# A change to a kernel

A Trainium2 kernel in Tile. Each change is traced through the code before it is run; then its result is given, and at the end why.

## The inputs

From the reference program:

~~~python
D_MODEL = 1024
BATCH = 1
SEQ = 256
DEPTH = 2
N_MEM = 256
POOL_WIDTH = 256
POOL_GROUPS = 4
POOL_GROUP_DIM = POOL_WIDTH // POOL_GROUPS
POOL_WINDOWS = (2, 4, 8, 16)
DA_HEADS = 4
DA_HEAD_DIM = 64
DA_V_DIM = 2 * DA_HEAD_DIM
DA_WIDTH = DA_HEADS * DA_V_DIM
CA_HEADS = 4
CA_HEAD_DIM = 64
CA_WIDTH = CA_HEADS * CA_HEAD_DIM
IN_SPLITS = (POOL_WIDTH, POOL_WIDTH + DA_WIDTH, POOL_WIDTH + 2 * DA_WIDTH, POOL_WIDTH + 3 * DA_WIDTH)
IN_WIDTH = POOL_WIDTH + 3 * DA_WIDTH + CA_WIDTH
N_BRANCH = 3
D_FF = 2816
ROPE_THETA = 500000.0
ROPE_DIM = DA_HEAD_DIM // 4
Q_BLOCK = 128
NORM_EPS = 1e-6
LAMBDA_STD = 0.1
kernel_name = "hybrid_pool_diffattn_memxattn_macaron_encoder"
_drawn_inputs = setup_inputs
def setup_inputs(seed: int = 0) -> dict:
    key = jax.random.key(seed)
    ks = jax.random.split(key, 32)
    f32 = jnp.float32
    def nrm(k, shape, fan_in):
        return jax.random.normal(k, shape, f32) * (fan_in ** -0.5)
    def gain(k, shape):
        return 1.0 + 0.05 * jax.random.normal(k, shape, f32)
    L, D = DEPTH, D_MODEL
    return {
        "x": jax.random.normal(ks[0], (BATCH, SEQ, D), f32),
        "mem": jax.random.normal(ks[1], (BATCH, N_MEM, D), f32),
        "positions": jnp.broadcast_to(jnp.arange(SEQ, dtype=jnp.int32), (BATCH, SEQ)),
        "ffn1_pre_g": gain(ks[2], (L, D)),
        "ffn1_w_up": nrm(ks[3], (L, D, 2 * D_FF), D),
        "ffn1_w_down": nrm(ks[4], (L, D_FF, D), D_FF),
        "ffn1_post_g": gain(ks[5], (L, D)),
        "mix_pre_g": gain(ks[6], (L, D)),
        "w_in": nrm(ks[7], (L, D, IN_WIDTH), D),
        "pool_w": nrm(ks[8], (L, POOL_GROUPS, POOL_GROUP_DIM, POOL_GROUP_DIM), POOL_GROUP_DIM),
        "pool_scale": gain(ks[9], (L, POOL_WIDTH)),
        "da_lambda_q1": LAMBDA_STD * jax.random.normal(ks[10], (L, DA_HEAD_DIM), f32),
        "da_lambda_k1": LAMBDA_STD * jax.random.normal(ks[11], (L, DA_HEAD_DIM), f32),
        "da_lambda_q2": LAMBDA_STD * jax.random.normal(ks[12], (L, DA_HEAD_DIM), f32),
        "da_lambda_k2": LAMBDA_STD * jax.random.normal(ks[13], (L, DA_HEAD_DIM), f32),
        "da_subln_g": gain(ks[14], (L, DA_V_DIM)),
        "mem_norm_g": gain(ks[15], (L, D)),
        "w_mem_kv": nrm(ks[16], (L, D, 2 * CA_WIDTH), D),
        "w_gate": nrm(ks[17], (L, D, N_BRANCH * D), D),
        "b_gate": 0.01 * jax.random.normal(ks[18], (L, N_BRANCH * D), f32),
        "w_br_pool": nrm(ks[19], (L, POOL_WIDTH, D), POOL_WIDTH),
        "w_br_da": nrm(ks[20], (L, DA_WIDTH, D), DA_WIDTH),
        "w_br_ca": nrm(ks[21], (L, CA_WIDTH, D), CA_WIDTH),
        "w_out": nrm(ks[22], (L, D, D), D),
        "mix_post_g": gain(ks[23], (L, D)),
        "ffn2_pre_g": gain(ks[24], (L, D)),
        "ffn2_w_up": nrm(ks[25], (L, D, 2 * D_FF), D),
        "ffn2_w_down": nrm(ks[26], (L, D_FF, D), D_FF),
        "ffn2_post_g": gain(ks[27], (L, D)),
    }
def setup_inputs(seed=0):
    import zlib
    import numpy as np
    out = dict(_drawn_inputs(seed))
    spreads = {}
    factors = {}
    for name, (base, spread) in spreads.items():
        noise = np.random.default_rng([zlib.crc32(name.encode()), seed]).standard_normal(out[name].shape)
        drawn = base * np.exp(spread * noise) if base else spread * noise
        out[name] = __import__('jax').numpy.asarray(drawn.astype(out[name].dtype))
    for name, factor in factors.items():
        out[name] = (out[name] * factor).astype(out[name].dtype)
    return out
~~~

## The kernel

This version passes the check below.

~~~python
import math
from contextlib import ExitStack
import concourse.bass as bass
import concourse.tile as tile
from concourse import mybir
from concourse.masks import make_identity
from concourse._compat import with_exitstack
F32 = mybir.dt.float32
F32R = mybir.dt.float32r
BF16 = mybir.dt.bfloat16
I32 = mybir.dt.int32
AF = mybir.ActivationFunctionType
ALU = mybir.AluOpType
AX = mybir.AxisListType
P = 128
D = 1024
KT = D // P
S = 256
DEPTH = 2
D_FF = 2816
NUP = D_FF // P
NPR = NUP // 2
EPS = 1e-6
MAGIC = 12582912.0
TURN = 6.283185
HEADS = 4
QSCALE = 64 ** -0.5
WARM = 11
FINE = 5
T_DOWN = 26
T_UP = 36
T_ROPE = 13
T_SC = (242, 336)
PLAN = [[(t[0], int(t[1:])) for t in plan.split()] for plan in (
    "u2 d0 u3 d1 u4 d2 u5 d3 u6 d4 u7 d5 u8 d6 u9 d7 u10",
    "s0 d0 u3 d1 u4 d2 g5 d3 d4 u7 d5 u8 d6 u9 d7 u10",
)]
T_KT = (200, 222)
T_DA = (186, 210, 278, 302)
T_PV = (193, 218, 285, 310)
T_LN = (232, 324)
T_CA = (372, 396)
T_CAV = (391, 402)
N_CST = 2 * S + 16 + 80
@with_exitstack
def encoder_kernel(ctx, tc, x_d, xt_d, mem_d, memt_d, pos_d, w_d, gains_d, cols_d, lamv_d, poolw_d, cst_d, out_d):
    nc = tc.nc
    PSUM = bass.MemoryType.PSUM
    const = ctx.enter_context(tc.tile_pool(name="const", bufs=1))
    rawp = ctx.enter_context(tc.tile_pool(name="rawp", bufs=5))
    wts = ctx.enter_context(tc.tile_pool(name="wts", bufs=5))
    xts = ctx.enter_context(tc.tile_pool(name="xts", bufs=2))
    hids = ctx.enter_context(tc.tile_pool(name="hids", bufs=12))
    s4 = ctx.enter_context(tc.tile_pool(name="s4", bufs=2))
    s2 = ctx.enter_context(tc.tile_pool(name="s2", bufs=8))
    gbp = ctx.enter_context(tc.tile_pool(name="gbp", bufs=2))
    small = ctx.enter_context(tc.tile_pool(name="small", bufs=8))
    accp = ctx.enter_context(tc.tile_pool(name="accp", bufs=4, space=PSUM))
    mmp = ctx.enter_context(tc.tile_pool(name="mmp", bufs=2, space=PSUM))
    def acc_bank():
        return accp.tile([P, 512], F32, name="acc")
    def ma_bank():
        return mmp.tile([P, 512], F32, name="ma")
    def mb_bank():
        return mmp.tile([P, 512], F32, name="mb")
    def t2(shape=(P, 512), dt=F32):
        return s2.tile(list(shape), dt, name="s2")
    def sm(n):
        return small.tile([P, n], F32, name="sm")
    x = [const.tile([P, D], F32, name=f"x{c}") for c in range(2)]
    def load_x(c):
        for b in range(2):
            fs = slice(b * 512, (b + 1) * 512)
            nc.sync.dma_start(out=x[c][:, fs], in_=x_d[c * P:(c + 1) * P, fs])
    def gain(row):
        g = gbp.tile([P, D], F32, name="gain")
        nc.sync.dma_start(out=g, in_=gains_d[row].partition_broadcast(P))
        return g
    nxt = [0, 0]
    first_low, first_high = [], []
    raws = []
    fine = [0]
    def load_unit(parts=1):
        raw = rawp.tile([P, 2048], F32, name="raw")
        n = 2048 // parts
        for i in range(parts):
            nc.sync.dma_start(out=raw[:, i * n:(i + 1) * n], in_=w_d[nxt[0]][:, i * n:(i + 1) * n])
        nxt[0] += 1
        raws.append(raw)
    def next_raw():
        if not raws:
            load_unit()
        return raws.pop(0)
    def split_unit(raw, parts):
        h = wts.tile([P, 2048], F32R, name="wh")
        l = wts.tile([P, 2048], F32R, name="wl")
        n = 2048 // parts
        for s in range(parts):
            cs = slice(s * n, (s + 1) * n)
            high = nc.scalar.copy(out=h[:, cs], in_=raw[:, cs])
            low = nc.vector.tensor_tensor(out=l[:, cs], in0=raw[:, cs], in1=h.bitcast(F32)[:, cs], op=ALU.subtract)
            if nxt[1] < 2:
                first_low.append(low)
                first_high.append(high)
        nxt[1] += 1
        return h, l
    def next_unit():
        parts = 4 if fine[0] > 0 else 2
        fine[0] -= 1
        return split_unit(next_raw(), parts)
    mhalf = const.tile([P, 4], F32, name="mhalf")
    nc.gpsimd.memset(mhalf, -0.5)
    ident = const.tile([P, P], F32, name="ident")
    make_identity(nc, ident)
    def issue_after(late, early):
        for i in late:
            tc.add_manual_dep(i.ins, early.ins.name, mybir.DependencyInfo(mybir.DependencyClass.NoSync, mybir.DependencyReason.DATA),
                              reason="issue order")
    def in_order(ins):
        for early, late in zip(ins, ins[1:]):
            issue_after([late], early)
    def rsqrt(v, n, r=None):
        r = sm(n) if r is None else r
        nc.gpsimd.tensor_tensor(out=r, in0=v, in1=mhalf[:, :n], op=ALU.pow)
        return r
    def rstd_of(halves, fold=1.0, between=None, into=None, listed=False):
        s, sq = sm(2), []
        for i, h in enumerate(halves):
            junk = small.tile([P, 512], BF16, name="junk", bufs=2)
            sq.append(nc.scalar.activation(out=junk, in_=h, func=AF.Square, scale=fold / 32.0, accum_out=s[:, i:i + 1]))
        v = sm(1)
        var = nc.vector.tensor_scalar(out=v, in0=s[:, 0:1], scalar1=s[:, 1:2], scalar2=fold * fold * EPS, op0=ALU.add, op1=ALU.add)
        if between:
            between(var)
        r = rsqrt(v, 1, into)
        return (var, sq) if listed else r
    def split(ps, h, l):
        high = nc.scalar.copy(out=h, in_=ps)
        return high, nc.vector.tensor_tensor(out=l, in0=ps, in1=h.bitcast(F32), op=ALU.subtract)
    def halves(t):
        return [t[:, 0:512], t[:, 512:1024]]
    def xt_pair():
        t = xts.tile([P, 2, 2, KT, P], F32R, name="xhl")
        return t[:, 0], t[:, 1], t.rearrange("p s c k t -> p (s c) k t")
    def gained_split(out, src, col):
        high = nc.scalar.activation(out=out[0], in_=src, func=AF.Copy, scale=col)
        return high, nc.vector.scalar_tensor_tensor(out=out[1], in0=src, scalar=col, in1=out[0].bitcast(F32), op0=ALU.mult, op1=ALU.subtract)
    def load_tokens(c, b):
        t = hids.tile([P, 4, P], F32, name="hid")
        nc.sync.dma_start(out=t, in_=xt_d[c][:, b * 512:(b + 1) * 512].rearrange("p (k t) -> p k t", t=P))
        return t
    def first_tokens(c, b, t, xx):
        cols = [3 * DEPTH + 4 * b + k for k in range(4)]
        return [gained_split((xx[0][:, c, 4 * b + k, :], xx[1][:, c, 4 * b + k, :]), t[:, k, :], colt[:, cols[k]:cols[k] + 1]) for k in range(4)]
    def pre_norm(c, src, g, xx, keep):
        xh, xl, _ = xx
        xn = s4.tile([P, D], F32, name="s4")
        def gained(var):
            for b in range(2):
                fs = slice(b * 512, (b + 1) * 512)
                issue_after([nc.vector.tensor_tensor(out=xn[:, fs], in0=src[b], in1=g[:, fs], op=ALU.mult)], var)
        r = rstd_of(src, 1.0, gained)
        for b in range(2):
            fs = slice(b * 512, (b + 1) * 512)
            nc.vector.tensor_scalar(out=xn[:, fs], in0=xn[:, fs], scalar1=r, scalar2=None, op0=ALU.mult)
        def turn():
            tps = []
            for b in range(2):
                ps = mb_bank()
                for k in range(4):
                    i = 4 * b + k
                    tps.append(nc.tensor.transpose(out=ps[:, k * P:(k + 1) * P], in_=xn[:, i * P:(i + 1) * P], identity=ident))
                pv = ps.rearrange("p (k t) -> p k t", t=P)
                split(pv, xh[:, c, b * 4:b * 4 + 4, :], xl[:, c, b * 4:b * 4 + 4, :])
                if keep is not None:
                    keep[c, b] = t2()
                    nc.scalar.copy(out=keep[c, b], in_=ps)
            return tps
        return turn
    def post_norm(c, banks, g, half_step):
        ts = [t2(), t2()]
        def gained(var):
            for b in range(2):
                nc.vector.tensor_tensor(out=ts[b], in0=banks[b], in1=g[:, b * 512:(b + 1) * 512], op=ALU.mult)
        r = rstd_of(banks, 2.0 if half_step else 1.0, gained)
        for b in range(2):
            fs = slice(b * 512, (b + 1) * 512)
            nc.vector.scalar_tensor_tensor(out=x[c][:, fs], in0=ts[b], scalar=r, in1=x[c][:, fs], op0=ALU.mult, op1=ALU.add)
    def mm3(out, pairs, first=True, last=True):
        n = 3 * len(pairs)
        done = []
        i = 0
        for (ah, al), (bh, bl) in pairs:
            for lhsT, rhs in ((ah, bh), (ah, bl), (al, bh)):
                done.append(nc.tensor.matmul(out=out, lhsT=lhsT, rhs=rhs, start=(first and i == 0), stop=(last and i == n - 1)))
                i += 1
        return done
    def kview(w):
        return w[0].rearrange("p (k m) -> p k m", k=KT), w[1].rearrange("p (k m) -> p k m", k=KT)
    def form_a(out, w, ms, xx):
        wh, wl = kview(w)
        return mm3(out, [((wh[:, k, ms], wl[:, k, ms]), (xx[0][:, :, k, :], xx[1][:, :, k, :])) for k in range(KT)])
    def form_a2(out, w, ms, xx):
        wh, wl = kview(w)
        full, low = out, out[:, 0:S]
        for k in range(KT):
            todo = [(full, wh, xx[2][:, :, k, :]), (low, wl, xx[2][:, 0:2, k, :])]
            if k == KT - 1:
                todo.reverse()
            for o, ww, rhs in todo:
                nc.tensor.matmul(out=o, lhsT=ww[:, k, ms], rhs=rhs, start=(k == 0 and o is full), stop=(k == KT - 1 and o is full))
    def form_b(out, w, c, xx):
        wh, wl = kview(w)
        return mm3(out, [((xx[0][:, c, k, :], xx[1][:, c, k, :]), (wh[:, k, :], wl[:, k, :])) for k in range(KT)])
    def half_b(w, i, c, xx):
        wh, wl = (t.rearrange("p (k m) -> p k m", k=4) for t in w)
        return [((xx[0][:, c, 4 * i + k, :], xx[1][:, c, 4 * i + k, :]), (wh[:, k, :], wl[:, k, :])) for k in range(4)]
    def form_b2(out, lo, hi, c, xx):
        return mm3(out, half_b(lo, 0, c, xx) + half_b(hi, 1, c, xx))
    def rows_chunk(c, banks, todo, lhs_of, first, last):
        done = []
        for b in range(2):
            fs = slice(b * 512, (b + 1) * 512)
            for (w, kk) in todo:
                wh = w[0].rearrange("p (k m) -> p k m", k=2)
                wl = w[1].rearrange("p (k m) -> p k m", k=2)
                for k in range(2):
                    ah, al = lhs_of(c, kk, k)
                    for i, (a, ww) in enumerate(((ah, wh), (ah, wl), (al, wh))):
                        done.append(nc.tensor.matmul(
                            out=banks[b], lhsT=a, rhs=ww[:, k, fs],
                            start=(kk == first and k == 0 and i == 0),
                            stop=(kk == last and k == 1 and i == 2),
                        ))
        return done
    def tail(banks, todo, lhs_of, first, last, g_post, half_step, finish, between):
        for c in range(2):
            if banks[c] is None:
                banks[c] = [acc_bank(), acc_bank()]
            done = rows_chunk(c, banks[c], todo, lhs_of, first, last)
            if c == 0:
                between()
            if c == 1 and tps:
                issue_after(tps, done[T_DOWN])
            post_norm(c, banks[c], g_post, half_step)
            tps = finish(c)
        return tps
    def ffn(i, xx, late, kept, g_post, finish, ahead, raw_rstd=None):
        fine[0] = FINE
        hid = {}
        acc = [[None, None], [None, None]]
        def lhs_of(c, kk, k):
            return hid[kk][0][:, c, k, :], hid[kk][1][:, c, k, :]
        pending = []
        def flush(leave=0):
            while len(pending) > leave:
                pending.pop(0)()
        def down(p):
            w = next_unit()
            if p == 0:
                for c in range(2):
                    acc[c] = [acc_bank(), acc_bank()]
            for c in range(2):
                rows_chunk(c, acc[c], [(w, p)], lhs_of, 0, NPR - 1)
                flush(1 - c)
        def turned(hn, c, ps):
            def turn():
                tp = mb_bank()
                n = 2 * len(ps)
                for u in range(n):
                    nc.tensor.transpose(out=tp[:, u * P:(u + 1) * P], in_=hn[:, u * P:(u + 1) * P], identity=ident)
                for j, p in enumerate(ps):
                    if p not in hid:
                        hid[p] = (hids.tile([P, 2, 2, P], F32R, name="hid"), hids.tile([P, 2, 2, P], F32R, name="hid"))
                    tv = tp[:, j * S:(j + 1) * S].rearrange("p (u t) -> p u t", u=2)
                    split(tv, hid[p][0][:, c], hid[p][1][:, c])
            pending.append(turn)
        def swiglu(p, c, ps):
            sg, hn = t2((P, S)), t2((P, S))
            if raw_rstd:
                nc.scalar.activation(out=sg, in_=ps[:, 0:S], func=AF.Silu, scale=raw_rstd[c])
                nc.vector.scalar_tensor_tensor(out=hn, in0=ps[:, S:2 * S], scalar=raw_rstd[c], in1=sg, op0=ALU.mult, op1=ALU.mult)
            else:
                nc.scalar.activation(out=sg, in_=ps[:, 0:S], func=AF.Silu)
                nc.vector.tensor_tensor(out=hn, in0=ps[:, S:2 * S], in1=sg, op=ALU.mult)
            turned(hn, c, [p])
        def up(p, c, ws, bank=ma_bank):
            ps = bank()
            now = form_b2(ps, ws[0], ws[1], c, xx)
            flush()
            swiglu(p, c, ps)
            return now
        def up_both(p):
            ws = (next_unit(), next_unit())
            for c in range(2):
                up(p, c, ws)
        def product(out, at, w, first=True, last=True):
            wv = [t.rearrange("p (k m) -> p k m", k=4) for t in w]
            return mm3(out, [(at(k), (wv[0][:, k, :], wv[1][:, k, :])) for k in range(4)], first, last)
        def tokens(c, b):
            return lambda k: (xx[0][:, c, 4 * b + k, :], xx[1][:, c, 4 * b + k, :])
        def add(out, a, b):
            nc.vector.tensor_tensor(out=out, in0=a, in1=b, op=ALU.add)
        if kept:
            sums = xts.tile([P, 2, 4 * 4, P], F32R, name="xhl")
            def summed(j):
                return lambda k: (sums[:, 0, 4 * j + k, :], sums[:, 1, 4 * j + k, :])
        def token_sums():
            a11, a12, a21, a22 = (kept[c, b] for c in range(2) for b in range(2))
            s1 = t2()
            nc.vector.tensor_tensor(out=s1, in0=a22, in1=a21, op=ALU.subtract)
            nc.vector.tensor_tensor(out=a21, in0=a11, in1=a21, op=ALU.subtract)
            nc.vector.scalar_tensor_tensor(out=a11, in0=s1, scalar=-1.0, in1=a11, op0=ALU.mult, op1=ALU.subtract)
            nc.vector.scalar_tensor_tensor(out=a12, in0=a11, scalar=-1.0, in1=a12, op0=ALU.mult, op1=ALU.subtract)
            for j, t in enumerate((s1, a11, a21, a12)):
                split(t.rearrange("p (k t) -> p k t", t=P), sums[:, 0, 4 * j:4 * j + 4, :], sums[:, 1, 4 * j:4 * j + 4, :])
        def group(p, start):
            def turn(c, value, gate):
                nc.scalar.activation(out=gate, in_=gate, func=AF.Silu)
                nc.vector.scalar_tensor_tensor(out=value, in0=value, scalar=-1.0, in1=gate, op0=ALU.mult, op1=ALU.mult)
                turned(value, c, [p, p + 1])
            if start:
                ws = (next_unit(), next_unit())
                done = up(p, 0, ws, acc_bank)
                w11, w21 = next_raw(), next_raw()
                a, e = ma_bank(), ma_bank()
                done += product(a, tokens(0, 0), split_unit(w11, 2))
                done += product(e, tokens(0, 1), split_unit(w21, 2))
                issue_after(late, done[T_UP])
                s, g0 = t2(), t2()
                nc.scalar.copy(out=s, in_=a)
                add(g0, s, e)
                up(p, 1, ws, acc_bank)
                p += 1
                token_sums()
                w12, w22 = next_raw(), next_raw()
            else:
                w11, w12, w22, w21 = (next_raw() for _ in range(4))
                a = ma_bank()
                product(a, tokens(0, 0), split_unit(w11, 2))
                flush()
                s = t2()
                nc.scalar.copy(out=s, in_=a)
            add(w11, w11, w12)
            d = mb_bank()
            product(d, summed(0), split_unit(w11, 2))
            flush()
            add(w11, w11, w22)
            add(w12, w12, w22)
            b = mb_bank()
            product(b, summed(1), split_unit(w11, 2))
            u2, u3 = t2(), t2()
            add(u2, s, b)
            c = ma_bank()
            product(c, summed(2), split_unit(w12, 2))
            add(u3, u2, c)
            add(u2, u2, d)
            if not start:
                e, g0 = ma_bank(), s
                product(e, tokens(0, 1), split_unit(w21, 2))
                add(g0, s, e)
            v1 = t2()
            add(v1, u3, d)
            add(w21, w21, w11)
            g = ma_bank()
            if start:
                product(g, tokens(1, 1), split_unit(w21, 2))
                add(u3, u3, g)
                turn(1, v1, u3)
            f = mb_bank()
            product(f, summed(3), split_unit(w22, 2))
            add(u2, u2, f)
            turn(0, u2, g0)
            if not start:
                product(g, tokens(1, 1), split_unit(w21, 2))
                add(u3, u3, g)
                turn(1, v1, u3)
        def up_first(p, ws):
            banks = [ma_bank(), ma_bank()]
            for j, w in enumerate(ws):
                for c in range(2):
                    mm3(banks[c], half_b(w, j, c, xx), j == 0, j == 1)
            for c in range(2):
                swiglu(p, c, banks[c])
        if raw_rstd:
            ws = [(next_unit(), next_unit())]
            hs, ls = first_high, first_low
            (ha, la), (hb, lb), (hc, lc), (hd, ld) = (zip(*late[c, b]) for b in range(2) for c in range(2))
            in_order([*ha, *hs[0:4], *hb, *hc, hs[4], hs[5], *hd, *hs[6:8]])
            in_order([*la, *ls[0:4], *lb, *lc, ls[4], ls[5], *ld, *ls[6:8]])
            ws.append((next_unit(), next_unit()))
            for c in range(2):
                rstd_of(halves(x[c]), 1.0, None, raw_rstd[c])
            up_first(0, ws[0])
            for c in range(2):
                up(1, c, ws[1], acc_bank)
        for n, (what, p) in enumerate(PLAN[bool(kept)]):
            if what == "d":
                down(p)
            elif what == "u":
                up_both(p)
            else:
                group(p, what == "s")
            if not kept and n == 5:
                ahead()
        if kept:
            ahead()
        todo = [(next_unit(), p) for p in range(NPR - 3, NPR)]
        return tail(acc, todo, lhs_of, 0, NPR - 1, g_post, True, finish, flush)
    cst = const.tile([P, N_CST], F32, name="cst")
    colt = const.tile([P, DEPTH * 3 + KT + DEPTH * KT], F32, name="colt")
    rst = const.tile([P, 2], F32, name="rst")
    rmem = const.tile([P, 2], F32, name="rmem")
    lamt = const.tile([P, DEPTH * 2], F32, name="lamt")
    lams = const.tile([P, DEPTH * 2], F32, name="lams")
    lamc = const.tile([P, DEPTH], F32, name="lamc")
    gsub = const.tile([P, DEPTH], F32, name="gsub")
    csd = const.tile([P, 2, 16], F32, name="csd")
    snd = const.tile([P, 2, 16], F32, name="snd")
    lam_init = [0.8 - 0.6 * math.exp(-0.3 * l) for l in range(DEPTH)]
    def setup():
        nc.sync.dma_start(out=cst, in_=cst_d)
        lv = t2((P, DEPTH, 2, 2, 64))
        nc.sync.dma_start(out=lv.rearrange("p l i j d -> p (l i j d)"), in_=lamv_d.partition_broadcast(P))
        pos_i = const.tile([P, 2], I32, name="pos_i")
        nc.sync.dma_start(out=pos_i, in_=pos_d)
        prod = t2((P, DEPTH, 2, 64))
        nc.vector.tensor_tensor(out=prod, in0=lv[:, :, :, 0, :], in1=lv[:, :, :, 1, :], op=ALU.mult)
        nc.vector.reduce_sum(out=lams, in_=prod.rearrange("p l i d -> p (l i) d"), axis=AX.X)
        pf = sm(2)
        nc.vector.tensor_copy(out=pf, in_=pos_i)
        inv = cst[:, 2 * S:2 * S + 16].rearrange("p (c f) -> p c f", c=2)
        rc = cst[:, 2 * S + 16:2 * S + 96].rearrange("p (j n) -> p j n", j=5)
        ang = t2((P, 2, 8))
        nc.vector.tensor_tensor(out=ang, in0=inv, in1=pf.unsqueeze(2).broadcast_to([P, 2, 8]), op=ALU.mult)
        angf = ang.rearrange("p c f -> p (c f)")
        pieces = t2((P, 3, 16))
        pb = const.tile([P, 2, 16], BF16, name="pb")
        for i in range(2):
            nc.vector.tensor_copy(out=pb[:, i, :], in_=angf)
            nc.vector.tensor_copy(out=pieces[:, i, :], in_=pb[:, i, :])
            nc.vector.tensor_tensor(out=angf, in0=angf, in1=pieces[:, i, :], op=ALU.subtract)
        nc.vector.tensor_copy(out=pieces[:, 2, :], in_=angf)
        pr = t2((P, 3, 5, 16))
        for i in range(3):
            nc.vector.tensor_tensor(out=pr[:, i], in0=rc, in1=pieces[:, i, :].unsqueeze(1).broadcast_to([P, 5, 16]), op=ALU.mult)
        prf = pr.rearrange("p i j n -> p (i j n)")
        tmp = t2((P, 240))
        def fract(t, tm):
            nc.vector.tensor_scalar(out=tm, in0=t, scalar1=MAGIC, scalar2=None, op0=ALU.add)
            nc.vector.tensor_scalar(out=tm, in0=tm, scalar1=-MAGIC, scalar2=None, op0=ALU.add)
            nc.vector.tensor_tensor(out=t, in0=t, in1=tm, op=ALU.subtract)
        fract(prf, tmp)
        turns = const.tile([P, 32], F32, name="turns")
        nc.vector.reduce_sum(out=turns[:, 0:16], in_=pr.rearrange("p i j n -> p n (i j)"), axis=AX.X)
        fract(turns[:, 0:16], tmp[:, 0:16])
        nc.vector.tensor_scalar(out=turns[:, 16:32], in0=turns[:, 0:16], scalar1=0.25, scalar2=None, op0=ALU.add)
        fract(turns[:, 16:32], tmp[:, 16:32])
        tv = turns.rearrange("p (z c f) -> p z c f", z=2, c=2)
        nc.scalar.activation(out=snd[:, :, 8:16], in_=tv[:, 0], func=AF.Sin, scale=TURN)
        nc.scalar.activation(out=snd[:, :, 0:8], in_=tv[:, 0], func=AF.Sin, scale=-TURN)
        nc.scalar.activation(out=csd[:, :, 0:8], in_=tv[:, 1], func=AF.Sin, scale=TURN)
        nc.vector.tensor_copy(out=csd[:, :, 8:16], in_=csd[:, :, 0:8])
    def preload(func, after):
        t = sm(1)
        i = nc.scalar.activation(out=t, in_=mhalf[:, 0:1], func=func)
        if after is not None:
            issue_after([i], after)
        return i
    def softmax_exp(banks, z):
        mx = sm(4)
        for m, b in enumerate(banks):
            nc.vector.reduce_max(out=mx[:, 2 * m:2 * m + 2], in_=b.rearrange("p (h k) -> p h k", h=2), axis=AX.X)
        nm = sm(4)
        nc.vector.tensor_scalar(out=nm, in0=mx, scalar1=-QSCALE, scalar2=None, op0=ALU.mult)
        es = []
        for m, b in enumerate(banks):
            e = t2((P, 2, S))
            for hh in range(2):
                i = 2 * m + hh
                last_exp[0] = nc.scalar.activation(out=e[:, hh, :], in_=b[:, hh * S:(hh + 1) * S], func=AF.Exp,
                                                   scale=QSCALE, bias=nm[:, i:i + 1], accum_out=z[:, i:i + 1])
            es.append(e)
        return es
    last_exp = [None]
    def lambdas():
        nc.scalar.activation(out=lamt, in_=lams, func=AF.Exp)
        for l in range(DEPTH):
            nc.vector.tensor_scalar(out=lamc[:, l:l + 1], in0=lamt[:, 2 * l:2 * l + 1], scalar1=lamt[:, 2 * l + 1:2 * l + 2],
                                    scalar2=lam_init[l], op0=ALU.subtract, op1=ALU.add)
            g = nc.vector.tensor_scalar(out=gsub[:, l:l + 1], in0=colt[:, l * 3 + 2:l * 3 + 3], scalar1=1.0 - lam_init[l], scalar2=None, op0=ALU.mult)
            issue_after([g], first_low[3])
        nc.vector.tensor_scalar(out=lamc, in0=lamc, scalar1=-1.0, scalar2=None, op0=ALU.mult)
    def transposed(a, ins):
        tp = mb_bank()
        for hh in range(2):
            for kt in range(2):
                i = hh * 2 + kt
                ins.append(nc.tensor.transpose(out=tp[:, i * P:(i + 1) * P], in_=a[:, hh, kt * P:(kt + 1) * P], identity=ident))
        at = t2((P, 2, 2, P))
        nc.scalar.copy(out=at.rearrange("p h k q -> p (h k q)"), in_=tp)
        return at
    def mem_scale():
        for c in range(2):
            m = []
            for b in range(2):
                t = hids.tile([P, 512], F32, name="hid")
                nc.sync.dma_start(out=t, in_=mem_d[c * P:(c + 1) * P, b * 512:(b + 1) * 512])
                m.append(t)
            rstd_of(m, 1.0, None, rmem[:, c:c + 1])
    def mem_gain(l):
        mm = xt_pair()
        for b in range(4):
            t = hids.tile([P, 2, 2, P], F32, name="hid")
            nc.sync.dma_start(out=t, in_=memt_d[:, b * 512:(b + 1) * 512].rearrange("p (k c t) -> p k c t", k=2, c=2))
            for i in range(2):
                k = 2 * b + i
                col = 3 * DEPTH + KT + KT * l + k
                gained_split((mm[0][:, :, k, :], mm[1][:, :, k, :]), t[:, i], colt[:, col:col + 1])
        return mm
    def mix(l, xx, late, mm, finish):
        fine[0] = FINE
        if l == 0:
            lambdas()
        colb = l * 3
        qkT = wts.tile([P, 2, 2, HEADS, P], F32, name="wh")
        qT, kT = qkT[:, 0], qkT[:, 1]
        kv = wts.tile([P, 2048], F32, name="wl")
        v = kv[:, 0:1024].rearrange("p (c m) -> p c m", c=2)
        qc = kv[:, 1024:1536].rearrange("p (t s) -> p t s", t=2)
        kc = kv[:, 1536:2048].rearrange("p (t s) -> p t s", t=2)
        held = rawp.tile([P, 2048], F32, name="raw")
        vc, up, pooled, pw = (held[:, a:b].rearrange("p (t s) -> p t s", t=2) for a, b in ((0, 512), (512, 1056), (1056, 1568), (1568, 1824)))
        nc.sync.dma_start(out=pw, in_=poolw_d[l])
        ws = [next_unit() for _ in range(4)]
        done, wait = [], []
        for c in range(2):
            qk = s4.tile([P, D], F32, name="s4")
            for p in range(2):
                ps = ma_bank()
                now = form_b2(ps, ws[2 * p], ws[2 * p + 1], c, xx)
                done += now
                if c == 0 and p == 1:
                    issue_after(late, done[T_UP])
                issue_after(wait, now[T_ROPE])
                wait = []
                nc.scalar.copy(out=qk[:, p * 512:(p + 1) * 512], in_=ps)
            g = qk.rearrange("p (g d) -> p g d", d=64)
            a = t2((P, 16, 16))
            b = t2((P, 16, 16))
            nc.vector.tensor_tensor(out=a, in0=g[:, :, 0:16], in1=csd[:, c, :].unsqueeze(1).broadcast_to([P, 16, 16]), op=ALU.mult)
            nc.vector.tensor_tensor(out=b[:, :, 0:8], in0=g[:, :, 8:16], in1=snd[:, c, 0:8].unsqueeze(1).broadcast_to([P, 16, 8]), op=ALU.mult)
            nc.vector.tensor_tensor(out=b[:, :, 8:16], in0=g[:, :, 0:8], in1=snd[:, c, 8:16].unsqueeze(1).broadcast_to([P, 16, 8]), op=ALU.mult)
            nc.vector.tensor_tensor(out=g[:, :, 0:16], in0=a, in1=b, op=ALU.add)
            for dst, off in ((qT, 0), (kT, 512)):
                tp = mb_bank()
                for h in range(HEADS):
                    wait.append(nc.tensor.transpose(out=tp[:, h * P:(h + 1) * P], in_=qk[:, off + h * P:off + (h + 1) * P], identity=ident))
                nc.scalar.copy(out=dst[:, c], in_=tp.rearrange("p (h t) -> p h t", h=HEADS))
        ws = [next_unit() for _ in range(2)]
        fill, placed = [], []
        def place(at):
            placed.append((at, []))
            return placed[-1][1]
        for c in range(2):
            ps = ma_bank()
            now = form_b2(ps, ws[0], ws[1], c, xx)
            fill += now
            issue_after(wait, now[T_ROPE])
            wait = []
            nc.scalar.copy(out=v[:, c, :], in_=ps)
        w = next_unit()
        ps = ma_bank()
        for t in range(2):
            fill += form_a(ps[:, t * S:(t + 1) * S], w, slice(t * P, (t + 1) * P), xx)
        nc.vector.memset(up[:, :, 0:8], 0.0)
        nc.vector.memset(up[:, :, S + 8:S + 16], 0.0)
        nc.scalar.copy(out=up[:, :, 8:S + 8], in_=ps.rearrange("p (t s) -> p t s", t=2))
        w = next_unit()
        ps = ma_bank()
        for t in range(2):
            fill += form_a(ps[:, t * S:(t + 1) * S], w, slice(t * P, (t + 1) * P), xx)
        nc.scalar.copy(out=qc.rearrange("p t s -> p (t s)"), in_=ps)
        def da_scores(c, ins):
            scores = [(acc_bank(), acc_bank()) for _ in range(2)]
            for h in range(HEADS):
                for m in range(2):
                    rs = slice(64 * m, 64 * m + 64)
                    ins.append(nc.tensor.matmul(out=scores[h // 2][m][:, h % 2 * S:(h % 2 + 1) * S], lhsT=qT[rs, c, h, :], rhs=kT[rs, :, h, :],
                                                start=True, stop=True))
            return scores
        def da(c, scores):
            for hp in range(2):
                z = sm(4)
                e0, e1 = softmax_exp(scores[hp], z)
                if hp == 0:
                    ob = acc_bank()
                r = sm(4)
                nc.vector.reciprocal(out=r, in_=z)
                nr = sm(2)
                nc.vector.tensor_scalar(out=nr, in0=r[:, 2:4], scalar1=lamc[:, l:l + 1], scalar2=None, op0=ALU.mult)
                for hh in range(2):
                    nc.vector.tensor_scalar(out=e0[:, hh, :], in0=e0[:, hh, :], scalar1=r[:, hh:hh + 1], scalar2=None, op0=ALU.mult)
                    nc.vector.scalar_tensor_tensor(out=e0[:, hh, :], in0=e1[:, hh, :], scalar=nr[:, hh:hh + 1], in1=e0[:, hh, :],
                                                   op0=ALU.mult, op1=ALU.add)
                at = transposed(e0, place(T_DA[2 * c + hp]))
                pv = place(T_PV[2 * c + hp])
                for hh in range(2):
                    h = 2 * hp + hh
                    for kt in range(2):
                        pv.append(nc.tensor.matmul(out=ob[:, h * P:(h + 1) * P], lhsT=at[:, hh, kt, :], rhs=v[:, kt, h * P:(h + 1) * P],
                                                   start=(kt == 0), stop=(kt == 1)))
            return ob
        def da_norm(c, ob):
            ss = sm(4)
            for h in range(HEADS):
                junk = small.tile([P, 512], BF16, name="junk", bufs=2)
                nc.scalar.activation(out=junk[:, 0:P], in_=ob[:, h * P:(h + 1) * P], func=AF.Square, scale=P ** -0.5, accum_out=ss[:, h:h + 1])
            vv = sm(4)
            nc.vector.tensor_scalar(out=vv, in0=ss, scalar1=EPS, scalar2=None, op0=ALU.add)
            r = rsqrt(vv, 4)
            on = t2((P, HEADS, P))
            nc.vector.tensor_tensor(out=on, in0=ob.rearrange("p (h e) -> p h e", h=HEADS), in1=r.unsqueeze(2).broadcast_to([P, HEADS, P]), op=ALU.mult)
            tp = mb_bank()
            ln = place(T_LN[c])
            for h in range(HEADS):
                ln.append(nc.tensor.transpose(out=tp[:, h * P:(h + 1) * P], in_=on[:, h, :], identity=ident))
            tv = tp.rearrange("p (h q) -> p h q", h=HEADS)
            nc.scalar.activation(out=yh[:, c, 2:6, :], in_=tv, func=AF.Copy, scale=gsub[:, l:l + 1])
            nc.vector.scalar_tensor_tensor(out=yl[:, c, 2:6, :], in0=tv, scalar=gsub[:, l:l + 1], in1=yh.bitcast(F32)[:, c, 2:6, :],
                                           op0=ALU.mult, op1=ALU.subtract)
        ob = da(0, da_scores(0, []))
        ws = [next_unit() for _ in range(2)]
        for c in range(2):
            ps = ma_bank()
            fill += form_b2(ps, ws[0], ws[1], c, mm)
            wait = place(T_KT[c])
            kt = pooled[:, c, :].rearrange("p (t d) -> p t d", t=2)
            nc.scalar.activation(out=kt.rearrange("p t d -> p (t d)"), in_=ps[:, 0:S], func=AF.Copy, scale=rmem[:, c:c + 1])
            nc.vector.tensor_scalar(out=vc[:, c, :], in0=ps[:, S:2 * S], scalar1=rmem[:, c:c + 1], scalar2=None, op0=ALU.mult)
            tp = mb_bank()
            for t in range(2):
                wait.append(nc.tensor.transpose(out=tp[:, t * P:(t + 1) * P], in_=kt[:, t, :], identity=ident))
            nc.scalar.copy(out=kc[:, :, c * P:(c + 1) * P], in_=tp[:, 0:S].rearrange("p (t j) -> p t j", t=2))
        yh, yl, _ = xt_pair()
        da_norm(0, ob)
        da_norm(1, da(1, da_scores(1, place(T_SC[0]))))
        scores, sc = [(acc_bank(), acc_bank()) for _ in range(2)], place(T_SC[1])
        for c in range(2):
            cs = slice(c * P, (c + 1) * P)
            for t in range(2):
                for m in range(2):
                    rs = slice(64 * m, 64 * m + 64)
                    sc.append(nc.tensor.matmul(out=scores[c][m][:, t * S:(t + 1) * S], lhsT=qc[rs, t, cs], rhs=kc[rs, t, :], start=True, stop=True))
        for c in range(2):
            z = sm(4)
            es = softmax_exp(scores[c], z)
            r = sm(4)
            nc.vector.reciprocal(out=r, in_=z)
            yb = acc_bank()
            for m in range(2):
                for t in range(2):
                    i = 2 * m + t
                    nc.vector.tensor_scalar(out=es[m][:, t, :], in0=es[m][:, t, :], scalar1=r[:, i:i + 1], scalar2=None, op0=ALU.mult)
                pt = transposed(es[m], place(T_CA[c]))
                pv = place(T_CAV[c])
                for t in range(2):
                    hs = slice((2 * t + m) * 64, (2 * t + m) * 64 + 64)
                    for kt in range(2):
                        pv.append(nc.tensor.matmul(out=yb[64 * m:64 * m + 64, t * P:(t + 1) * P], lhsT=vc[:, kt, hs], rhs=pt[:, t, kt, :],
                                                   start=(kt == 0), stop=(kt == 1)))
            split(yb[:, 0:256].rearrange("p (t q) -> p t q", t=2), yh[:, c, 6:8, :], yl[:, c, 6:8, :])
        rcnt = cst[:, 0:2 * S].rearrange("p (t s) -> p t s", t=2)
        W = S + 16
        pa = s4.tile([P, 2, W], F32, name="s4")
        pb = s4.tile([P, 2, W], F32, name="s4")
        nc.vector.tensor_tensor(out=pa[:, :, 1:W], in0=up[:, :, 0:W - 1], in1=up[:, :, 1:W], op=ALU.add)
        lo, hi = slice(0, 64), slice(64, 128)
        cen = slice(8, 8 + S)
        nc.vector.tensor_tensor(out=pooled[lo, 0, :], in0=pa[lo, 0, cen], in1=rcnt[lo, 0, :], op=ALU.mult)
        nc.vector.tensor_tensor(out=pb[:, :, 2:W - 1], in0=pa[:, :, 1:W - 2], in1=pa[:, :, 3:W], op=ALU.add)
        nc.vector.tensor_tensor(out=pooled[hi, 0, :], in0=pb[hi, 0, cen], in1=rcnt[hi, 0, :], op=ALU.mult)
        nc.vector.tensor_tensor(out=pa[:, 1, 4:W - 3], in0=pb[:, 1, 2:W - 5], in1=pb[:, 1, 6:W - 1], op=ALU.add)
        nc.vector.tensor_tensor(out=pooled[lo, 1, :], in0=pa[lo, 1, cen], in1=rcnt[lo, 1, :], op=ALU.mult)
        nc.vector.tensor_tensor(out=pb[hi, 1, 8:W - 7], in0=pa[hi, 1, 4:W - 11], in1=pa[hi, 1, 12:W - 3], op=ALU.add)
        nc.vector.tensor_tensor(out=pooled[hi, 1, :], in0=pb[hi, 1, cen], in1=rcnt[hi, 1, :], op=ALU.mult)
        nc.vector.tensor_tensor(out=pooled, in0=pooled, in1=up[:, :, cen], op=ALU.subtract)
        ps = mb_bank()
        for t in range(2):
            nc.tensor.matmul(out=ps[:, t * S:(t + 1) * S], lhsT=pw[:, t, :], rhs=pooled[:, t, :], start=True, stop=True)
        for t in range(2):
            sc = colt[:, colb + t:colb + t + 1]
            pv = ps[:, t * S:(t + 1) * S].rearrange("p (c s) -> p c s", c=2)
            nc.scalar.activation(out=yh[:, :, t, :], in_=pv, func=AF.Copy, scale=sc)
            nc.vector.scalar_tensor_tensor(out=yl[:, :, t, :], in0=pv, scalar=sc, in1=yh.bitcast(F32)[:, :, t, :],
                                           op0=ALU.mult, op1=ALU.subtract)
        gates = {}
        for br in range(3):
            bias = gain(l * 10 + 7 + br)
            for b in range(2):
                lo, hi = next_unit(), next_unit()
                for c in range(2):
                    ps = ma_bank()
                    fill += form_b2(ps, lo, hi, c, xx)
                    gt = hids.tile([P, 512], F32, name="hid")
                    nc.vector.tensor_tensor(out=gt, in0=ps, in1=bias[:, b * 512:(b + 1) * 512], op=ALU.add)
                    gates[br, b, c] = gt
        for at, ins in placed:
            issue_after(ins, fill[at])
        for b in range(2):
            for c in range(2):
                for br in range(3):
                    gt = gates[br, b, c]
                    sg = nc.scalar.activation(out=gt, in_=gt, func=AF.Sigmoid)
                    issue_after([sg], last_exp[0])
        preload(AF.Silu, sg)
        mg = xt_pair()
        turns = []
        ws = [(next_unit(), next_unit()) for _ in range(2)]
        spans = [(0, 2), (2, 6), (6, 8)]
        def merged(b, c):
            banks = [ma_bank(), mb_bank(), acc_bank()]
            wv = [tuple(t.rearrange("p (k m) -> p k m", k=4) for t in w) for w in ws[b]]
            for i, (k0, k1) in enumerate(spans):
                mm3(banks[i], [((yh[:, c, k, :], yl[:, c, k, :]), (wv[k // 4][0][:, k % 4, :], wv[k // 4][1][:, k % 4, :]))
                               for k in range(k0, k1)])
            if len(turns) > 1:
                turns.pop(0)()
            ts = [gates[br, b, c] for br in range(3)]
            for br in range(3):
                nc.vector.tensor_tensor(out=ts[br], in0=banks[br], in1=ts[br], op=ALU.mult)
                if br == 1:
                    nc.vector.tensor_tensor(out=ts[0], in0=ts[0], in1=ts[1], op=ALU.add)
            nc.vector.tensor_tensor(out=ts[0], in0=ts[0], in1=ts[2], op=ALU.add)
            def turn():
                tp = mb_bank()
                for k in range(4):
                    nc.tensor.transpose(out=tp[:, k * P:(k + 1) * P], in_=ts[0][:, k * P:(k + 1) * P], identity=ident)
                tv = tp.rearrange("p (k t) -> p k t", k=4)
                split(tv, mg[0][:, c, 4 * b:4 * b + 4, :], mg[1][:, c, 4 * b:4 * b + 4, :])
            turns.append(turn)
        for c in range(2):
            for b in range(2):
                merged(b, c)
        turns.pop(0)()
        def lhs_of(c, kk, k):
            return mg[0][:, c, 2 * kk + k, :], mg[1][:, c, 2 * kk + k, :]
        g_post = gain(l * 10 + 4)
        todo = [(next_unit(), i) for i in range(4)]
        return tail([None, None], todo, lhs_of, 0, 3, g_post, False, finish, turns.pop(0))
    stages = []
    for l in range(DEPTH):
        stages += [("ffn", l, 0), ("mix", l, 2), ("ffn", l, 5)]
    preload(AF.Silu, None)
    cur = xt_pair()
    xt = {(0, 0): load_tokens(0, 0)}
    nc.sync.dma_start(out=colt, in_=cols_d)
    load_unit(4)
    xt[1, 0] = load_tokens(1, 0)
    xt[0, 1] = load_tokens(0, 1)
    load_unit(4)
    xt[1, 1] = load_tokens(1, 1)
    load_unit(2)
    for c in range(2):
        load_x(c)
    warm = s2.tile([P, 512], BF16, name="s2")
    nc.vector.memset(warm, 0.0)
    wb = acc_bank()
    for _ in range(WARM):
        nc.tensor.matmul(out=wb, lhsT=warm[:, 0:P], rhs=warm, start=True, stop=True)
    late = {cb: first_tokens(*cb, xt[cb], cur) for cb in ((0, 0), (1, 0), (0, 1), (1, 1))}
    kept = None
    for i, (kind, l, row) in enumerate(stages):
        nx = {}
        def finish(c):
            if i + 1 == len(stages):
                for b in range(2):
                    fs = slice(b * 512, (b + 1) * 512)
                    nc.sync.dma_start(out=out_d[c * P:(c + 1) * P, fs], in_=x[c][:, fs])
                return []
            if c == 0:
                nx["xx"] = xt_pair()
                nx["kept"] = {} if stages[i + 1][0] == "ffn" else None
                nx["g"] = gain(stages[i + 1][1] * 10 + stages[i + 1][2])
            return pre_norm(c, halves(x[c]), nx["g"], nx["xx"], nx["kept"])()
        if kind == "ffn":
            def ahead():
                if i == 0:
                    setup()
                    mem_scale()
                if row == 0:
                    nx["mem"] = mem_gain(l)
            late = ffn(i, cur, late, kept, gain(l * 10 + row + 1), finish, ahead, [rst[:, c:c + 1] for c in range(2)] if i == 0 else None)
        else:
            late = mix(l, cur, late, mem, finish)
        cur, mem, kept = nx.get("xx"), nx.get("mem"), nx.get("kept")
def _constants(np):
    c = np.zeros((P, N_CST), np.float32)
    pos = np.arange(S)
    for gi, w in enumerate((2, 4, 8, 16)):
        cnt = np.clip(pos + w // 2, 0, S) - np.clip(pos - w // 2, 0, S)
        rows = slice(64 * (gi % 2), 64 * (gi % 2) + 64)
        cols = slice((gi // 2) * S, (gi // 2 + 1) * S)
        c[rows, cols] = (1.0 / cnt).astype(np.float32)
    inv = 500000.0 ** (-np.arange(0, 16, 2) / 16.0)
    c[:, 2 * S:2 * S + 16] = np.tile(inv.astype(np.float32), 2)
    num = 0x28BE60DB9391054A7F09D5F47D4D377
    bits = 124
    rest = num
    for j in range(5):
        top = rest.bit_length()
        sh = max(top - 12, 0)
        piece = rest >> sh
        c[:, 2 * S + 16 + 16 * j:2 * S + 32 + 16 * j] = np.float32(math.ldexp(piece, sh - bits))
        rest -= piece << sh
    return c
def _pack(a, np):
    L = DEPTH
    units = []
    def cols(w, idx):
        units.append(np.ascontiguousarray(w[:, idx].reshape(KT, P, 256).transpose(1, 0, 2)).reshape(P, 2048))
    def block(w, half, col):
        units.append(np.ascontiguousarray(w[512 * half:512 * half + 512, col:col + 512].reshape(4, P, 512).transpose(1, 0, 2)).reshape(P, 2048))
    def wide(w, idx):
        both = w[:, idx]
        for half in range(2):
            block(both, half, 0)
    def rows(w, j):
        units.append(np.ascontiguousarray(w[256 * j:256 * (j + 1)].reshape(2, P, D).transpose(1, 0, 2)).reshape(P, 2048))
    def ffn(up, down, first):
        def pair(p):
            wide(up, np.r_[256 * p:256 * p + 256, D_FF + 256 * p:D_FF + 256 * p + 256])
        if first:
            pair(0)
            pair(1)
        for what, p in PLAN[not first]:
            if what == "d":
                rows(down, p)
            elif what == "u":
                pair(p)
            else:
                gate = 256 * p + 256 * (what == "s")
                value = D_FF + gate
                order = [(0, gate), (0, value), (1, value), (1, gate)]
                if what == "s":
                    pair(p)
                    order.insert(1, order.pop())
                for half, col in order:
                    block(up, half, col)
        for p in range(NPR - 3, NPR):
            rows(down, p)
    for l in range(L):
        ffn(a["ffn1_w_up"][l], a["ffn1_w_down"][l], l == 0)
        wi = a["w_in"][l]
        for s in (256, 768, 1280):
            wide(wi, slice(s, s + 512))
        for s in (0, 1792):
            cols(wi, slice(s, s + 256))
        wide(a["w_mem_kv"][l], slice(0, 512))
        for i in range(6):
            wide(a["w_gate"][l], slice(512 * i, 512 * i + 512))
        br = np.concatenate([a["w_br_pool"][l], a["w_br_da"][l], a["w_br_ca"][l]], axis=0)
        for i in range(2):
            wide(br, slice(512 * i, 512 * i + 512))
        for j in range(4):
            rows(a["w_out"][l], j)
        ffn(a["ffn2_w_up"][l], a["ffn2_w_down"][l], False)
    return np.stack(units)
def kernel(**inputs):
    import numpy as np
    import concourse.bacc as bacc
    from concourse.bass_utils import run_bass_kernel_spmd
    a = {k: np.asarray(v) for k, v in inputs.items()}
    L = DEPTH
    norms = ("ffn1_pre_g", "ffn1_post_g", "mix_pre_g", "mem_norm_g", "mix_post_g", "ffn2_pre_g", "ffn2_post_g")
    gains = np.concatenate([np.concatenate([np.stack([a[n][l] for n in norms]), a["b_gate"][l].reshape(3, D)]) for l in range(L)])
    cols = []
    for l in range(L):
        cols += [a["pool_scale"][l].reshape(2, P), a["da_subln_g"][l].reshape(1, P)]
    cols += [g.reshape(KT, P) for g in (a["ffn1_pre_g"][0], *a["mem_norm_g"])]
    cols = np.ascontiguousarray(np.concatenate(cols, axis=0).T)
    lamv = np.concatenate([a[n][l] for l in range(L) for n in ("da_lambda_q1", "da_lambda_k1", "da_lambda_q2", "da_lambda_k2")])
    poolw = np.zeros((L, P, 2, P), np.float32)
    for g in range(4):
        r = slice(64 * (g % 2), 64 * (g % 2) + 64)
        poolw[:, r, g // 2, r] = a["pool_w"][:, g]
    arrays = {
        "x": np.ascontiguousarray(a["x"][0]),
        "xt": np.ascontiguousarray(a["x"][0].reshape(2, P, KT, P).transpose(0, 3, 2, 1)).reshape(2, P, D),
        "mem": np.ascontiguousarray(a["mem"][0]),
        "memt": np.ascontiguousarray(a["mem"][0].reshape(S, KT, P).transpose(2, 1, 0)).reshape(P, KT * S),
        "pos": np.ascontiguousarray(a["positions"].reshape(2, P).T),
        "w": _pack(a, np),
        "gains": gains,
        "cols": cols,
        "lamv": lamv,
        "poolw": poolw,
        "cst": _constants(np),
    }
    nc = bacc.Bacc("TRN2", target_bir_lowering=False, num_devices=1, dynamic_dma_scratch_size=1024)
    args = [nc.dram_tensor(f"in_{n}", v.shape, mybir.dt.from_np(v.dtype), kind="ExternalInput").ap() for n, v in arrays.items()]
    out = nc.dram_tensor("out", (S, D), F32, kind="ExternalOutput").ap()
    with tile.TileContext(nc) as tc:
        encoder_kernel(tc, *args, out)
    r = run_bass_kernel_spmd(nc, [{f"in_{n}": v for n, v in arrays.items()}], core_ids=[0])
    return np.asarray(r.results[0]["out"]).reshape(1, S, D)
~~~

## The check

Each version is built for the chip and then run in the instruction-level simulator with its race detector on. The run must end, and the outputs must be finite and agree with the reference within bounds. A version can fail by a data race, a semaphore race, a deadlock, NaN or inf, wrong values, a read of memory that it has not written, or a refusal by the build. The simulator fills memory that was never written with NaN and refuses most reads of bytes that still belong to an earlier tile. Tile gives a tile its slot at its first write; tiles of one tag take their slots in the order in which the code first writes them, while other ready work may be reordered; a deadlock over slots is found when the kernel is built.

## Change 1, to the kernel above

~~~diff
--- before.py
+++ after.py
@@ -52,7 +52,7 @@
     xts = ctx.enter_context(tc.tile_pool(name="xts", bufs=2))
     hids = ctx.enter_context(tc.tile_pool(name="hids", bufs=12))
     s4 = ctx.enter_context(tc.tile_pool(name="s4", bufs=2))
-    s2 = ctx.enter_context(tc.tile_pool(name="s2", bufs=8))
+    s2 = ctx.enter_context(tc.tile_pool(name="s2", bufs=7))
     gbp = ctx.enter_context(tc.tile_pool(name="gbp", bufs=2))
     small = ctx.enter_context(tc.tile_pool(name="small", bufs=8))
     accp = ctx.enter_context(tc.tile_pool(name="accp", bufs=4, space=PSUM))
~~~

### Trace

1. The diff has one hunk: `s2 = ctx.enter_context(tc.tile_pool(name="s2", bufs=8))` becomes `bufs=7`. It touches the tag "s2" only, that is, every tile made by `t2()` plus `warm`. No shape, index, PSUM bank or semaphore line changes, and SBUF use shrinks by one slot. The question is therefore how many s2 tiles must be alive together.

2. Start of the kernel: `warm` takes one slot and is released after the 11 warm matmuls. In stage 0, `swiglu` makes `sg, hn` per token half. `sg` ends when `hn` is written, and `hn` ends when its `turn` runs. `up_both` leaves at most one or two `hn` pending, and `down` flushes them. Peak is about 3 to 4 of 7.

3. `setup()` runs from `ahead()` at n == 5, after `d2`, where `flush(1 - c)` with c = 1 has emptied `pending`. Its tiles are `lv`, `prod`, `ang`, `pieces`, `pr`, `tmp`. Even with all six held at once, 6 fits in 7. Nothing stops here.

4. `mix`, stage 1: the rope tiles `a, b` are two per c and end at the add into `g`. In `da`, `e0, e1` and `at` make three per head pair, and the next pair's `e0, e1` bring five. Does the placed order close a cycle? The transposes wait on matmuls such as `fill[186]`, and these write PSUM and later `hids` tiles, not s2. So the placed edges add delay without needing an s2 slot. Cross attention has two `es` and two `pt` per c, and older ones drain by the same argument.

5. Tail of stage 1: `post_norm(0)` writes two `ts`, released by the update of `x[0]`. The next stage is "ffn", so `nx["kept"] = {}`, and `pre_norm` does `keep[c, b] = t2()` for b = 0, 1. c = 1 repeats this: two `ts`, released, then two more kept tiles. Peak is 2 + 2, then 4. At the end of the tail four kept tiles live on.

6. Stage 2 has `kept` filled, so PLAN[1] starts with `s0`, calling `group(0, True)`. First trip, by hand:
   - `up(p, 0, ws, acc_bank)` writes `sg0` (5), then `hn0` (6). `sg0` is released after the product: 5 live (four kept, `hn0`). `hn0` is pending.
   - `nc.scalar.copy(out=s, in_=a)` gives 6, and `add(g0, s, e)` gives 7. All slots are now taken, and this still fits.
   - `up(p, 1, ws, acc_bank)` calls `flush()`, which transposes `hn0`, so it is released: 6 live (four kept, `s`, `g0`).
   - `swiglu` writes `sg1`: 7 live.
   - `scalar_tensor`-free branch: `nc.vector.tensor_tensor(out=hn, in0=ps[:, S:2 * S], in1=sg, op=ALU.mult)` first writes `hn1`, an eighth tile.

7. Can any of the seven be freed before `hn1` is written?
   - `sg1` is an input of that same instruction, so it cannot.
   - `s` is read later by `add(u2, s, b)`, where `u2` is itself an s2 tile written after `hn1`.
   - `g0` is read by `turn(0, u2, g0)`, later still.
   - The four kept tiles are read in `token_sums()`, called after `up(p, 1, ...)`. Could the scheduler pull that work forward to release them? Its first instruction, `nc.vector.tensor_tensor(out=s1, in0=a22, in1=a21, op=ALU.subtract)`, first writes `s1`, an s2 tile that follows `hn1` in the tag's order. It therefore cannot get a slot before `hn1` does. `a21` is overwritten only after `s1` has read it, the rewritten `a11` reads `s1`, and `a12` reads `a11`. None of the four ends before `s1` exists.

   All seven holders wait on work behind `hn1`, and `hn1` waits on a slot.

8. Could `s` or `g0` come later than `sg1` instead? The code writes `s` and `g0` before calling `up(p, 1, ...)`, and first writes of one tag keep that order. Even the other order would not help: after `hn1`, the set four kept, `s`, `g0`, `hn1` plus `s1` is again eight. `hn1` is flushed only after `product(d, summed(0), ...)`, which needs the sums made from `s1`. With the earlier 8 slots both counts fit exactly, which agrees with that version passing.

9. Other fault kinds: fewer slots add no access, and Tile's dependency tracking supplies the waits, so no race or stale read is in view before the stop. Space only falls. The cycle at `hn1` in stage 2 holds on every schedule, and slot allocation happens while the kernel is built. The forecast is a slot deadlock found by the build.

Verdict before the run: it deadlocks (chance of passing: 3 in 100).

### Result

The version deadlocked.

~~~text
DeadlockException: Deadlock detected!
Tile gain_4793 (needed by I-4794, InstDMACopy from kernel.py::77) is waiting for a slot of tag 'gain' (without tag= or offset=, a tile's tag is its name) of pool 'gbp' (bufs=2); all of that tag's slots are held by gain_3335, gain_4676.
Tile s2_3470 (needed by I-3472, InstTensorTensor from kernel.py::285) is waiting for a slot of tag 's2' (without tag= or offset=, a tile's tag is its name) of pool 's2' (bufs=7); all of that tag's slots are held by s2_3227, s2_3236, s2_3324, s2_3333, s2_3433, s2_3434, s2_3469.
Tile wh_3609 (needed by I-3611, InstTensorCopy from kernel.py::100) is waiting for a slot of tag 'wh' (without tag= or offset=, a tile's tag is its name) of pool 'wts' (bufs=5); all of that tag's slots are held by wh_3492, wh_3518, wh_3540, wh_3564, wh_3586.
Tile raw_3803 (needed by I-3804, InstDMACopy from kernel.py::87) is waiting for a slot of tag 'raw' (without tag= or offset=, a tile's tag is its name) of pool 'rawp' (bufs=5); all of that tag's slots are held by raw_3607, raw_3669, raw_3681, raw_3758, raw_3795.
If the tiles on a line above must be live at the same time, raise bufs= for their tag or give some of them another tag.
  line 903, in kernel: with tile.TileContext(nc) as tc:
~~~

## Trying a fix

Steps 6 to 8 found it: s2_3470, needed at kernel.py::285, is the eighth tile behind `bufs=7`, and the s2 line lists the seven holders of step 7. A repair must take `s` and `g0` off the tag, since step 8 shows that reordering them is not enough.

~~~diff
--- before.py
+++ after.py
@@ -328,5 +328,5 @@
                 done += product(e, tokens(0, 1), split_unit(w21, 2))
                 issue_after(late, done[T_UP])
-                s, g0 = t2(), t2()
+                s, g0 = halves(s4.tile([P, D], F32, name="s4"))
                 nc.scalar.copy(out=s, in_=a)
                 add(g0, s, e)
~~~

One s4 tile of `[P, D]` holds both `[P, 512]` operands, so s2 peaks at six around `hn1` and again at `s1`. The `xn` of the first token half frees an s4 slot before this tile, and the other `xn` ends at its transposes, which wait only on `done[T_UP]`. The next use of s4 is the following norm. SBUF does not grow. The remaining risk is a tight hold in `mix` hidden by this stop, though its s2 tiles drain in order. Chance of passing: 91 in 100.

The patched version passed the check.

The patch cures the fault for the check, and `bufs=7` stays. The patched version was not run on a chip. The cause's "must take `s` and `g0` off the tag" is too strong, because moving either one leaves seven s2 tiles for seven slots. Nor does step 8 show that reordering is never enough: it counts only an order in which `s` and `g0` are written before `s1`. By count, first writing them after `token_sums()` would leave six s2 tiles at `hn1` and at `s1`; this was not run. The forecast's "wait only on `done[T_UP]`" is also false, since those transposes need their `xn` values and `mb` banks too. The patch gives up a spare s4 slot in each `group(p, True)`.

## Why change 1 failed

By the stated check, tiles of one tag get their slots at first write, in code order. Lowering `bufs` is therefore safe only if enough earlier holders can end without a later tile of that tag. Here none could, with a need of 4 + 2 + 2 = 8. Before the change the eighth slot protected these lines. The waits on the other tags are likely consequences of the stopped work.

On a chip. The build stops while the instructions are being ordered, so no program exists and nothing reaches a chip.

The trace in hindsight. The forecast was right. Steps 6 and 7 decided it, and the result agrees with their count.

Step 4 has a false detail: matmuls "such as `fill[186]`" write "PSUM and later `hids` tiles". Counted from the code, indices 0 to 47 are v, 48 to 95 the pool input, 96 to 143 qc, and 144 to 191 the memory keys and values. Index 186 therefore belongs to the last of these, which is evacuated into `pooled` and `vc`; the gate products with their `hids` tiles start at 192. No s2 tile is involved, so the conclusion there stands.

The failing run shows one order only; that no other order of the unchanged code escapes rests on steps 7 and 8, read from the code. The patched version passed with seven s2 slots once `s` and `g0` had left the tag, which bears out that count and shows that the rest of the kernel builds with seven.

To carry over. When `bufs` of a shared tag is lowered, count the live tiles at each first write, including long-lived ones such as `kept`, and check whether the work that would free them first needs a later slot of the same tag.
